# A change to a kernel

A Trainium2 kernel in raw Bass. Each change is traced through the code before it is run; then its result is given, and at the end why.

## The inputs

From the reference program:

~~~python
D_MODEL = 1024
BATCH = 1
SEQ = 128
DEPTH = 2
DEC_BATCH = 1
DEC_SEQ = 128
PAST_LEN = 128
GRID_W = 64
N_EVEN = (DEPTH + 1) // 2
N_ODD = DEPTH // 2
EPS = 1e-6
SSD_HEADS = 16
SSD_HEAD_DIM = 64
D_SSD = SSD_HEADS * SSD_HEAD_DIM
SSD_GROUPS = 2
SSD_STATE = 128
SSD_CONV = 5
SSD_CHUNK = 128
CONV_DIM = D_SSD + 2 * SSD_GROUPS * SSD_STATE
ATT_HEADS = 16
ATT_KV_HEADS = 4
ATT_REP = ATT_HEADS // ATT_KV_HEADS
ATT_HEAD_DIM = 64
D_ATT = ATT_HEADS * ATT_HEAD_DIM
ATT_KV_DIM = ATT_KV_HEADS * ATT_HEAD_DIM
WINDOW = 128
ATT_BLOCK = 128
ATT_SCALE = ATT_HEAD_DIM ** -0.5
ROPE_BASE = 10000.0
GLA_HEADS = 4
GLA_DK = D_MODEL // 2
GLA_DV = D_MODEL
GLA_HEAD_K = GLA_DK // GLA_HEADS
GLA_HEAD_V = GLA_DV // GLA_HEADS
GLA_LOWRANK = 16
GLA_GATE_NORM = 16.0
GLA_CHUNK = 64
N_EXPERT_GROUPS = 4
EXPERTS_PER_GROUP = 4
N_EXPERTS = N_EXPERT_GROUPS * EXPERTS_PER_GROUP
TOP_K = 2
D_EXPERT = 512
D_IN_EVEN = D_SSD + CONV_DIM + 2 * SSD_HEADS + D_ATT + 2 * ATT_KV_DIM
~~~

The reference program's inputs, by name, type and shape:

~~~text
x_prompt: float32 [1, 128, 1024]
x_sample: float32 [1, 128, 1024]
cache_k_attn: float32 [1, 1, 128, 4, 64]
cache_v_attn: float32 [1, 1, 128, 4, 64]
state_ssd_fwd: float32 [1, 1, 16, 64, 128]
state_ssd_bwd: float32 [1, 1, 16, 64, 128]
state_gla_fwd: float32 [1, 1, 4, 128, 256]
state_gla_bwd: float32 [1, 1, 4, 128, 256]
c: float32 [1, 1024]
c_ctx: float32 [1024]
w_ada: float32 [2, 1024, 6144]
b_ada: float32 [2, 6144]
norm_mix_w: float32 [2, 1024]
norm_ffn_w: float32 [2, 1024]
w_in_even: float32 [1, 1024, 4128]
conv_w: float32 [1, 5, 1536]
conv_b: float32 [1, 1536]
dt_bias_fwd: float32 [1, 16]
dt_bias_bwd: float32 [1, 16]
a_log_fwd: float32 [1, 16]
a_log_bwd: float32 [1, 16]
d_skip: float32 [1, 16]
ssd_norm_w: float32 [1, 1024]
attn_sink: float32 [1, 16]
w_out_even: float32 [1, 2048, 1024]
w_in_odd: float32 [1, 1024, 3104]
w_gk2_fwd: float32 [1, 16, 512]
b_gk_fwd: float32 [1, 512]
w_gk2_bwd: float32 [1, 16, 512]
b_gk_bwd: float32 [1, 512]
gla_norm_w: float32 [1, 256]
w_out_odd: float32 [1, 1024, 1024]
w_router_group: float32 [2, 1024, 4]
b_router_group: float32 [2, 4]
w_router_expert: float32 [2, 1024, 16]
b_router_expert: float32 [2, 16]
w_gate_exp: float32 [2, 16, 1024, 512]
w_up_exp: float32 [2, 16, 1024, 512]
w_down_exp: float32 [2, 16, 512, 1024]
final_norm_w: float32 [1024]
~~~

## The kernel

This version passes the check below. Parts that the changes do not touch are left out, as marked.

~~~python
from contextlib import ExitStack
import numpy as np
import concourse.bass as bass
from concourse import mybir
F32 = mybir.dt.float32
ACT = mybir.ActivationFunctionType
ALU = mybir.AluOpType
AX = mybir.AxisListType
P = 128
D = 1024
KT = D // P
T = 256
NS = 2
GRID_W = 64
# ... lines 15 to 23 left out
NE, FE = 16, 512
FT = FE // P
CHUNK = 2048
RING = 6
PER_EXPERT = 6
PAIRS = NE // 2
DEEP = 2 * PER_EXPERT
CAP = 64
PAIR_ORDER = [(a, c) for c in range(PER_EXPERT) for a in range(2)]
assert DEEP == 2 * RING and RING >= PER_EXPERT
# ... lines 34 to 39 left out
def constants():
# ... lines 41 to 46 left out
    c[MEAN_D] = 1.0 / D
    c[MEAN_V] = 1.0 / GV
    c[LE], c[GE], c[GT], c[LT] = k <= m, k >= m, k > m, k < m
    for n, cond in ((BLE, k <= m), (BGE, k >= m), (BGT, k > m), (BLT, k < m)):
        c[n] = (cond & same) / 16.0
    c[IOTA], c[IOTA + 1] = m - FAR, m + P - FAR
    quarter = 16
    inv = (np.float32(10000.0) ** (-np.arange(quarter, dtype=np.float32) / np.float32(quarter))).astype(np.float32)
    d = i % 64
    pos = np.where(d[:, None] < 32, m // GRID_W, m % GRID_W).astype(np.float32)
    ang = (pos * inv[d % quarter][:, None]).astype(np.float32)
    c[COS], c[SIN] = np.cos(ang), np.sin(ang)
    for q in range(P):
        if q % 32 < quarter:
            c[ROT][q + quarter, q] = -1.0
        else:
            c[ROT][q - quarter, q] = 1.0
    return np.ascontiguousarray(c.transpose(1, 0, 2))
DTX, DTA, DTT, DTE, DTU, DTL, DT, TE, WS = 0, 64, 128, 192, 256, 320, 384, 448, 480
CBM = 512
GSS, GRM = 400, 408
MX, NEGM, RSUM, SNKD, SNKE, RINV = 0, 16, 32, 48, 64, 80
(LG, GMAX, OHG, GEX, EPR, EL, EMX, OH1, P2, M2, OH2, DEN, GPR, LOC, EX, RMS, RTOK, CMB, VAL, VMX, SEL, RK, CNT, LBR) = \
    (0, 40, 48, 56, 64, 96, 104, 120, 128, 136, 144, 152, 156, 160, 168, 176, 180, 192, 224, 232, 256, 288, 320, 328)
HUGE = 1e30
def build(nc, A, O):
    with ExitStack() as ctx:
        def sb(name, shape):
            return ctx.enter_context(nc.sbuf_tensor(name, shape, F32))
        sems = {}
        def S(name):
            if name not in sems:
                sems[name] = ctx.enter_context(nc.semaphore(name))
            return sems[name]
        ring = sb("ring", [P, RING, CHUNK])
        cst = sb("cst", [P, NCONST, P])
        xT = sb("xT", [P, KT, T])
        hT = sb("hT", [P, KT, T])
        rows = sb("rows", [P, 2, P])
        feat = sb("feat", [P, 2 * P])
        csilu = sb("csilu", [P, KT, 32])
        mods = sb("mods", [P, 2, 48, NS])
        rstd = sb("rstd", [P, GH, T])
        conv = sb("conv", [P, CONV_TILES * (NS * (P + TAPS - 1) + T)])
        zs = sb("zs", [P, KT, T])
        yatt = sb("yatt", [P, KT, T])
        qT = sb("qT", [P, KT, T])
        kv = sb("kv", [P, NS, 512])
        xtok = sb("xtok", [P, NS, D])
        btok = sb("btok", [P, 2 * P])
        wide = sb("wide", [P, 6, 2048])
        wdt = sb("wdt", [P, KT, 32])
        wlr = sb("wlr", [P, KT, 32])
        wr = sb("wr", [P, 2, KT, 32])
        fold = sb("fold", [P, 32])
        br = sb("br", [P, 2, 20])
        dtb = sb("dtb", [P, 32])
        alog = sb("alog", [P, 32])
        dskb = sb("dskb", [P, HEADS])
        dsk = sb("dsk", [P, KT])
        sink = sb("sink", [P, HEADS])
        ckv = sb("ckv", [P, 2, 256])
        wg = sb("wg", [LOWRANK + 1, 2, 512])
        lr = sb("lr", [LOWRANK + 1, 2 * T])
        tiny = sb("tiny", [P, 1024])
        mean_row = sb("mean_row", [P, 32])
        need = ctx.enter_context(nc.sbuf_tensor("need", [P, 2], mybir.dt.int32))
        pref = sb("pref", [P, 4])
        eps = sb("eps", [P, 1])
        ps = ctx.enter_context(nc.psum_tensor("ps", [P, 8, 512], F32))
        zero = rows[:, :, :].rearrange("p a b -> p (a b)")
        def C(n):
            return cst[:, n, :]
        def W(i):
            return wide[:, i, :]
        xpf = conv[:, 0:CONV_TILES * NS * (P + TAPS - 1)]
        xpad = xpf.rearrange("p (a b c) -> p a b c", a=CONV_TILES, b=NS)
        hTf = hT[:, :, :].rearrange("p k t -> p (k t)")
        xbf = conv[:, CONV_TILES * NS * (P + TAPS - 1):]
        xbc = xbf.rearrange("p (k t) -> p k t", k=CONV_TILES)
# ... lines 127 to 133 stand in the diff
        ATT = xpf[:, 0:1024].rearrange("p (s h t) -> p s h t", s=NS, h=GH)
        ATB = xpf[:, 1024:2048].rearrange("p (s h t) -> p s h t", s=NS, h=GH)
        CT = W(0).rearrange("p (i t) -> p i t", i=PAIRS)
        DISP, DISW = W(2), W(3)
# ... lines 138 to 144 stand in the diff
        OUT_BANK = ((1, 2, 5, 6), (5, 6, 1, 2))
        STAT_BANK = {1: 0, 2: 0, 3: 0, 4: 4}
        TOK_BANK = (1, 2, 0, 3)
        TOK_ORDER = (0, 2, 1, 3)
        CT_BANK = (4, 5, 6, 4)
        O_HG = W(4)[:, 1024:1536].rearrange("p (k c) -> p k c", k=KT)
        O_ACT, O_SIL = W(5)[0:CAP, 512:1024], W(5)[0:CAP, 1024:1536]
        O_HT = W(4)[:, 1536:1792].rearrange("p (f c) -> p f c", f=FT)
        O_CT = W(5)[0:CAP, 1536:1792]
        O_DISP, O_DISW = W(5)[:, 1792:1920], W(5)[:, 1920:2048]
        O_YS = W(1)[0:CAP, 0:1024]
        def tk(s):
            return slice(s * P, (s + 1) * P)
        def heads(ap, n=HEADS):
            return ap.rearrange("p (h w) -> p h w", h=n)
        w_in = (A["w_in_even"][0], A["w_in_odd"][0])
        w_out = (A["w_out_even"][0], A["w_out_odd"][0])
        IN = ([1024 + 256 * i for i in range(6)] + [3616, 3872] + [256 * i for i in range(4)]
              + [2592 + 256 * i for i in range(4)],
              [256 * i for i in range(12)])
# ... lines 165 to 173 stand in the diff
                     ("a", 19), ("w", 15), ("a", 20), ("a", 21), ("a", 22), ("a", 23), ("o", 0), ("a", 24), ("a", 25),
                     ("a", 26), ("o", 1), ("a", 27), ("o", 2), ("a", 28), ("o", 3), ("a", 29), ("a", 30), ("a", 31)]
                  + [("o", c) for c in range(4, 8)] + [("a", i) for i in range(32, 40)]
                  + [("moe0", NE * PER_EXPERT), ("in1", len(IN[1])), ("out1", n_out), ("moe1", NE * PER_EXPERT)])
        for name, n in groups:
# ... lines 179 to 185 stand in the diff
                turn_of.append(uses[h])
                before.append(lately.get(h))
                lately[h] = at + j
            at += 1 if single else n
        for j in range(RING):
            before[pos["moe0"] + j] = pos["a", 29] if j < RING - 1 else pos["o", 7]
            before[pos["moe1"] + j] = pos["out1"] + (-1 if j < 4 else 0 if j == 4 else n_out - 1)
        def in_pos(l, j):
            return pos["in1"] + j if l else pos["w", j]
        def a_pos(i):
            return pos["a", i] if i >= 0 else pos["ada"] + KT + i
        def out_pos(c):
            return pos["out1"] + c
        def slot(n, k):
            return homes[home[n]].rearrange("p (k n) -> p k n", k=k)
        def wait_landed(pe, n, rounds=0):
            pe.wait_ge(S(f"landed{home[n]}"), rounds * 16 + 16 * turn_of[n])
        def stepper(eng, name):
            count = [0]
            def step(ins):
                count[0] += 1
                ins.then_inc(S(name), 1)
                eng.wait_ge(S(name), count[0])
            return step
        def row_order(x):
            return x.rearrange("c (p j) -> c p j", j=FT)
        def rows_of(x):
            return x.rearrange("c (j p) -> c p j", j=FT)
        AUX = {}
        for name, n in (("tok", 3), ("te", 1), ("seg", 8), ("st", 4), ("tok1", 2), ("seg1", 16), ("keys", 3)):
            for j in range(n):
                AUX[name, j] = len(AUX)
        def aux_bank(name, j):
            return 3 + AUX[name, j] % 2
        def w_bank(j):
            return 1 + (j % 4 if j < 6 else j % 2)
        GROUPS = 6
        P_EXP = [9, 18, 23, 28, 33, 38]
        def y_bank(s, h):
            return ((7, 0), (3, 4))[s][h // 2]
        def turned_bank(s, a):
            return ((5, 6), (7, 0))[s][a]
        def score_bank(g):
            return 3 if g % 2 else 5
        def group(g):
            return (8, 128, 8 * g) if g < 2 else (4, 256, 4 * (g - 2))
        def place(i, n):
            return (i % 2) * (n // 2) + i // 2
        def mm(pe, out, lhsT, rhs, first, last, shared=False):
            return pe.matmul(out, lhsT, rhs, start=first, stop=last, skip_group_check=shared)
        block = ctx.enter_context(nc.Block())
        @block.sync
        def _(sp):
            def load(n, src, k):
                sp.dma_start(slot(n, k), src).then_inc(S(f"landed{home[n]}"), 16)
            def wait_free(n):
                if before[n] is not None:
                    sp.wait_ge(S("slot_used"), before[n] + 1)
            def ada(i):
                n, (l, unit), k = a_pos(i), divmod((i + KT) // KT, 3), i % KT
                wait_free(n)
                sp.dma_start(homes[home[n]], A["w_ada"][l][k * P:(k + 1) * P, unit * UNIT:(unit + 1) * UNIT]).then_inc(S(f"landed{home[n]}"), 16)
            def out_load(c):
                n = pos["o", c]
                wait_free(n)
                load(n, w_out[0][1024 * (c // 4):1024 * (c // 4) + 1024, 256 * (c % 4):256 * (c % 4) + 256].rearrange("(k p) n -> p k n", p=P), KT)
            def w_in_load(l, j):
                n = in_pos(l, j)
                wait_free(n)
                load(n, w_in[l][:, IN[l][j]:IN[l][j] + 256].rearrange("(k p) n -> p k n", p=P), KT)
            sp.dma_start(cst[:, IDENT:MEAN_D + 1, :], A["consts"][:, IDENT:MEAN_D + 1, :]).then_inc(S("ident_in"), 16)
            for s, name in enumerate(("x_prompt", "x_sample")):
                sp.dma_start(xtok[:, s, :], A[name][0]).then_inc(S("x_in"), 16)
            for i in range(-KT, 0):
                ada(i)
            def expert(l, e, c):
# ... lines 262 to 270 stand in the diff
                elif name == "a":
                    if n == 34:
                        for m in range(RING - 1):
                            first_load(0, m)
                    if n == 38:
                        first_load(0, RING - 1)
                    ada(n)
                elif name == "o":
                    out_load(n)
            for l in range(2):
                if l:
                    for j in range(len(IN[1])):
                        w_in_load(1, j)
                    for j in range(n_out):
# ... lines 285 to 298 stand in the diff
                    sp.wait_ge(S("slot_used"), base + NE * PER_EXPERT)
                    with sp.Fori(0, NE) as e:
                        with sp.Fori(1, T // CAP) as r:
                            it = e * (T // CAP - 1) + r
                            for c in range(PER_EXPERT):
                                sp.wait_ge(S(f"o{l}_used"), it * PER_EXPERT + (c + 1 - PER_EXPERT))
                                sp.dma_start(ring[:, c, :], expert(l, e, c)).then_inc(S(f"o{l}_landed"), 16)
                    sp.wait_ge(S(f"o{l}_used"), (NE * (T // CAP - 1) + 1) * PER_EXPERT)
            for a in range(2):
                for s in range(NS):
                    sp.wait_ge(S("y_high" if a else "y_low"), s + 1)
                    sp.dma_start(O[s][0][:, 512 * a:512 * a + 512], xtok[:, s, 512 * a:512 * a + 512]).then_inc(S("y_stored"), 16)
            sp.wait_ge(S("y_stored"), 64)
        SET_UP = 7
        O_STEPS = 6
        SMALL = 16 * (7 + 8 + 2 + 1 + 4)
        PARTIAL = rstd[:, 1, :]
        @block.gpsimd
        def _(pool):
            def load(dst, src):
                pool.dma_start(dst, src).then_inc(S("small_in"), 16)
            def spread(src, n):
                return src.rearrange("(a n) -> a n", a=1).broadcast_to([P, n])
            pool.memset(wr[:, :, :, :], 0.0).then_inc(S("pad_zero"), 1)
            pool.wait_ge(S("slot_used"), KT)
            pool.memset(xpf, 0.0).then_inc(S("pad_zero"), 1)
            pool.wait_ge(S("pad_zero"), 1)
            load(wdt[:, :, :], w_in[0][:, 2560:2592].rearrange("(k p) n -> p k n", p=P))
            load(dtb[:, 0:16], spread(A["dt_bias_fwd"][0], 16))
            load(dtb[:, 16:32], spread(A["dt_bias_bwd"][0], 16))
            load(alog[:, 0:16], spread(A["a_log_fwd"][0], 16))
            load(alog[:, 16:32], spread(A["a_log_bwd"][0], 16))
            load(dskb[:, :], spread(A["d_skip"][0], 16))
            load(sink[:, :], spread(A["attn_sink"][0], 16))
            for l in range(2):
                load(wr[:, l, :, 0:4], A["w_router_group"][l].rearrange("(k p) n -> p k n", p=P))
                load(wr[:, l, :, 4:20], A["w_router_expert"][l].rearrange("(k p) n -> p k n", p=P))
                load(br[:, l, 0:4], spread(A["b_router_group"][l], 4))
                load(br[:, l, 4:20], spread(A["b_router_expert"][l], 16))
            load(ckv[:, 0, :], A["cache_k_attn"][0, 0].rearrange("t h d -> t (h d)"))
            load(ckv[:, 1, :], A["cache_v_attn"][0, 0].rearrange("t h d -> t (h d)"))
            load(wlr[:, :, :], w_in[1][:, 3072:3104].rearrange("(k p) n -> p k n", p=P))
            load(wg[0:16, 0, :], A["w_gk2_fwd"][0])
            load(wg[0:16, 1, :], A["w_gk2_bwd"][0])
            load(wg[16:17, 0, :], A["b_gk_fwd"])
            load(wg[16:17, 1, :], A["b_gk_bwd"])
            pool.wait_ge(S("dtA"), 1)
            pool.wait_ge(S("conv_done"), CONV_TILES)
            pool.wait_ge(S("consts_in"), 16)
            for n, (name, last) in enumerate((("", 0), ("seg", 3), ("seg", 7), ("seg1", 7))):
                if n:
                    pool.wait_ge(S("aux_raw"), AUX[name, last] + 1)
                a0 = DTA + 16 * n
                pool.tensor_tensor(heads(U), C(GE if n % 2 else LE)[:, None, :].broadcast_to([P, HEADS, P]),
                                   tiny[:, a0:a0 + 16][:, :, None].broadcast_to([P, HEADS, P]),
                                   ALU.mult).then_inc(S("U_ready"), 1)
            pool.wait_ge(S("proj_free"), 8)
            pool.wait_ge(S("small_in"), SMALL)
            pool.wait_ge(S("ssd_stored"), 32)
            for n, keys in enumerate((kv[:, 0, 0:256], kv[:, 1, 0:256], ckv[:, 0, :])):
                pool.tensor_copy(W(5)[:, n * 512:(n + 1) * 512].rearrange("p (j a d) -> p j a d", j=KVH, a=2),
                                 keys.rearrange("p (j d) -> p j d", j=KVH)[:, :, None, :].broadcast_to([P, KVH, 2, 64])).then_inc(S("keys_twice"), 1)
            for l in range(2):
                if l:
                    pool.wait_ge(S("gy_turned"), 4)
                    pool.wait_ge(S("mods"), 6)
                else:
                    pool.wait_ge(S("yss"), 1)
                    pool.wait_ge(S("aux_out"), len(AUX))
                    pool.wait_ge(S("mods"), 3)
                pool.tensor_copy(XG[:, :, T:T + NS], mods[:, l, 24:24 + KT, :]).then_inc(S("xg_shift"), 1)
                for k in range(KT):
                    pool.wait_ge(S("x_ready"), (2 * l + 1) * KT + k + 1)
                    pool.tensor_tensor(XG[:, k, 0:T].rearrange("p (s t) -> p s t", s=NS), xT[:, k, :].rearrange("p (s t) -> p s t", s=NS),
                                       mods[:, l, 32 + k, :][:, :, None].broadcast_to([P, NS, P]), ALU.mult).then_inc(S("xg"), 1)
                for a in range(2):
                    pool.wait_ge(S("h_mult"), 2 * l + a + 1)
                    pool.tensor_tensor(hT[:, 4 * a:4 * a + 4, tk(1)], hT[:, 4 * a:4 * a + 4, tk(1)],
                                       mods[:, l, 24 + 4 * a:28 + 4 * a, 1:2].broadcast_to([P, 4, P]), ALU.add).then_inc(S("h_sample"), 1)
            for k in range(KT):
                pool.wait_ge(S("x_ready"), 4 * KT + k + 1)
                pool.tensor_tensor(XG[:, k, 0:T], xT[:, k, :], feat[:, FINN + k:FINN + k + 1].broadcast_to([P, T]), ALU.mult).then_inc(S("xg"), 1)
        @block.tensor
        def _(pe):
            def used(ins):
                ins.then_inc(S("slot_used"), 1)
# ... lines 385 to 395 left out
            def narrow(i, w):
# ... lines 397 to 400 left out
                last.then_inc(S("parts"), 1)
            def ada(i):
# ... lines 403 to 406 left out
                for j in range(4):
                    last = mm(pe, ps[32 * j:32 * j + 32, 7, :], csilu[:, k, :], homes[home[n]][:, j * 512:(j + 1) * 512], k == 0, k == KT - 1)
# ... lines 409 to 432 left out
            def piece_by_k(n, b, i, also=None):
                wait_landed(pe, n)
                for k in range(KT):
                    wait_h(i, k)
                    if also is not None:
                        part = mm(pe, ps[32 * (k % 4):32 * (k % 4) + 32, 0, 0:T], also[:, k, :], hT[:, k, :], k < 4, k >= 4)
                        if k == KT - 1:
                            part.then_inc(S("parts"), 1)
# ... lines 441 to 443 left out
            def router_sums(l, k):
# ... lines 445 to 452 left out
                if k == KT - 1:
                    last.then_inc(S("parts"), 1)
            def half(n, b, m, src, by_token=False):
                if m == 0:
                    wait_landed(pe, n)
                for k in range(KT):
                    if n >= pos["o", 4] and n <= pos["o", 7] and m == 0:
                        pe.wait_ge(S("yatt"), GROUPS if k >= 6 else GROUPS - 1)
# ... lines 461 to 471 left out
            def even():
                def w_half(j, m):
                    if m == 0 and j >= 4:
                        pe.wait_ge(S("proj_free"), j - 3 if j < 6 else j - 1)
                    half(pos["w", j], w_bank(j), m, hT, j in (6, 7))
# ... lines 477 to 479 left out
                def out_half(c, m):
# ... lines 481 to 485 left out
                    half(pos["o", c], 0 if c < 4 else OUT_BANK[0][c - 4], m, yatt if c >= 4 else zs)
# ... lines 487 to 504 left out
                for j in range(6):
                    if j:
                        w_in(j)
                    else:
                        piece_by_k(pos["w", 0], w_bank(0), 0)
# ... lines 510 to 521 left out
                def tok(name, j, tiles, s):
                    b = aux(name, j)
                    for i, k in enumerate(tiles):
# ... lines 525 to 622 left out
                def scores(g):
# ... lines 624 to 630 left out
                    if g >= 2:
                        pe.wait_ge(S("yatt"), g - 1)
                    pe.wait_ge(S("aux_out"), len(AUX))
                    for i in range(nh):
                        h = h0 + i
                        r, j, i = 64 * (h % 2), (h // 4) * P, place(i, nh)
                        if g < 2:
                            last = mm(pe, ps[:, sb0 + i // 4, (i % 4) * P:(i % 4 + 1) * P], qT[r:r + 64, h // 2, tk(0)], KTC[r:r + 64, j:j + P], True, True)
                        else:
                            mm(pe, ps[:, sb0 + i // 2, (i % 2) * T:(i % 2) * T + P], qT[r:r + 64, h // 2, tk(1)], KTP[r:r + 64, j:j + P], True, True)
# ... lines 641 to 678 left out
                for b in range(2):
                    last = mm(pe, ps[:, 3 + b, :], C(ROT), qT[:, 4 * b:4 * b + 4, tk(1)], True, True)
# ... lines 681 to 729 left out
            def odd():
# ... lines 731 to 750 left out
                def outputs(s):
                    pe.wait_ge(S("gatt"), 2)
                    pe.wait_ge(S("state"), 6 if s else 3)
                    for h in range(GH):
# ... lines 755 to 765 left out
                        for n, (ch, q, st) in enumerate(sorted(terms, key=lambda x: x[0])):
# ... lines 767 to 835 left out
                def out(c):
                    for m in range(2):
                        half(out_pos(c), OUT_BANK[1][c], m, yatt)
# ... lines 839 to 842 left out
                out(2)
                tail(2)
                tail(3)
                out(3)
                for k in range(4, KT):
                    tail(k)
            def moe(l):
                def fill(i0, i1):
                    for i in range(i0, i1):
                        if l == 0:
                            ada(i)
                fill(32, 33)
                pe.wait_ge(S("parts_copied"), 2 * l + 2)
                for s in range(NS):
                    mm(pe, ps[:, 4, 32 * s:32 * s + 32], PARTS2[:, tk(s)], fold[:, :], True, True)
                for s in range(NS):
                    last = mm(pe, ps[:, 4, 64 + 32 * s:96 + 32 * s], PARTS2[:, T + s:T + s + 1].broadcast_to([P, P]), fold[:, :], True, True)
                last.then_inc(S("logits"), 1)
                fill(33, 34)
                spread(2 * l + 1)
                fill(34, 36)
                for n, g in enumerate(TOK_ORDER):
                    s, a = g // 2, g % 2
                    if s:
                        pe.wait_ge(S("h_sample"), 2 * l + a + 1)
                    else:
                        pe.wait_ge(S("h_prompt"), 8 * l + 4 * a + 4)
                    for k in range(4):
                        last = turn(ps[:, TOK_BANK[n], k * P:(k + 1) * P], hT[:, 4 * a + k, tk(s)])
                    last.then_inc(S("htok_raw"), 1)
                    if n == 1:
                        fill(36, 37)
                fill(37, 38)
                pe.wait_ge(S("sel"), l + 1)
                sel = [tiny[:, SEL + 16 * s:SEL + 16 * s + 16] for s in range(NS)]
                mm(pe, ps[:, 6, 0:16], C(LT), sel[0], True, True)
                mm(pe, ps[:, 6, 16:32], C(ONES), sel[0], True, False)
                mm(pe, ps[:, 6, 16:32], C(LT), sel[1], False, True)
                mm(pe, ps[:, 6, 32:48], C(ONES), sel[0], True, False)
                mm(pe, ps[:, 6, 32:48], C(ONES), sel[1], False, True).then_inc(S("rank_raw"), 1)
                fill(38, 39)
                base = pos[f"moe{l}"]
                def gate_or_up(bank, xs, n0, wait, mark, gathered=None):
                    na = len(xs)
                    for c in range(2):
                        if gathered is not None:
                            pe.wait_ge(S("hg_begun" if c == 0 else "hg"), gathered[c])
                        for a in range(na):
                            wait(n0 + c * na + a)
                        for k in range(4):
                            for a, x in enumerate(xs):
                                last = mm(pe, ps[a * CAP:(a + 1) * CAP, bank, :], x[:, 4 * c + k, :], slot(n0 + c * na + a, 4)[:, k, :],
                                          c == 0 and k == 0, c == 1 and k == 3)
                                if k == 3:
                                    mark(last)
                def down(bank, xs, n0, wait, mark):
                    na = len(xs)
                    for c in range(2):
                        for a in range(na):
                            wait(n0 + c * na + a)
                        for k in range(2):
                            for b in range(2):
                                for a, x in enumerate(xs):
                                    last = mm(pe, ps[a * CAP:(a + 1) * CAP, bank + b, :], x[:, 2 * c + k, :],
                                              slot(n0 + c * na + a, 2)[:, k, b * 512:(b + 1) * 512], c == 0 and k == 0, c == 1 and k == 1)
                                    if k == 1 and b == 1:
                                        mark(last)
                def gather(q, m, bank=0):
                    for s in range(NS):
                        if q == 0 and m == 0:
                            pe.wait_ge(S("disp"), 2 * l + s + 1)
                        for k in range(4 * m, 4 * m + 4):
                            last = mm(pe, ps[:, bank + k % 4 // 2, (k % 2) * T:(k % 2 + 1) * T], xtok[:, s, k * P:(k + 1) * P],
                                      DISP[:, q * T + s * D:(q + 1) * T + s * D], s == 0 and k % 2 == 0, s == 1, shared=True)
                    last.then_inc(S("gathered"), 1)
                def scatter(i, begin=False, end=False):
                    for m in range(KT):
                        last = mm(pe, ps[:, 4 + m // 2, (m % 2) * T:(m % 2 + 1) * T], YS[:, m * P:(m + 1) * P],
                                  CT[:, bass.ds(i, 1), :], begin and m % 2 == 0, False, shared=True)
                        if end and m % 2:
# ... lines 923 to 930 stand in the diff
                    gate_or_up(2, x, base, wait, used, (2 * l + 2, 14 * l + 2) if first else None)
                    if first:
                        if l == 0:
                            ada_turn(5)
                        pe.wait_ge(S("dispw"), l + 1)
                        turn_weights(0)
                        turn_weights(1)
                    gate_or_up(3, x, base + 4, wait, used)
                    if first:
                        turn_weights(2)
                        turn_weights(3)
                    if first:
                        pe.wait_ge(S("ct"), 4 * l + 4)
                    else:
                        pe.wait_ge(S("ys"), done * 2)
                    if not final:
                        gather(i // 2 + 1, i % 2)
                    pe.wait_ge(S("hact"), done + 1)
                    for f in range(FT):
                        last = turn(ps[:, 2, f * P:(f + 1) * P], HACT[:, f * P:(f + 1) * P])
                    last.then_inc(S("ht_raw"), 1)
                    if begin:
                        pe.wait_ge(S("mods"), 6)
                    if not first:
                        scatter(i - 1, begin)
                    pe.wait_ge(S("ht"), done + 1)
                    if not final:
                        pe.wait_ge(S("hg"), 14 * l + 2 * i + 4)
                    down(0, [HT[:, :, a * CAP:(a + 1) * CAP] for a in range(2)], base + 8, wait, used)
                def turn_weights(q):
                    if q == 3:
                        pe.wait_ge(S("ct"), 4 * l + 1)
                    for i in range(4 * q, 4 * q + 4):
                        last = turn(ps[:, CT_BANK[q], (i % 4) * P:(i % 4 + 1) * P], DISW[:, (i % 2) * D + (i // 2) * P:(i % 2) * D + (i // 2 + 1) * P])
                    last.then_inc(S("ct_raw"), 1)
                pe.wait_ge(S("htok"), 4 * l + 4)
                gather(0, 0, 2)
                gather(0, 1)
                fill(39, 40)
                for i in range(PAIRS):
                    pair(i, first=i == 0, final=i >= PAIRS - 2, begin=i == 1)
                pe.wait_ge(S("ys"), (l + 1) * PAIRS * 2)
                scatter(PAIRS - 1, end=True)
                pe.wait_ge(S("need"), l + 1)
                most = pe.value_load(need[0:1, l:l + 1], min_val=0, max_val=T)
                with pe.If(most > CAP):
                    pe.sem_inc(S(f"o{l}_used"), PER_EXPERT)
                    with pe.Fori(0, NE) as e:
                        with pe.Fori(1, T // CAP) as r:
                            it = e * (T // CAP - 1) + r
                            def wait(n):
                                pe.wait_ge(S(f"o{l}_landed"), it * (16 * PER_EXPERT))
                            def mark(ins):
                                ins.then_inc(S(f"o{l}_used"), 1)
                            pe.wait_ge(S(f"o{l}_v"), it * O_STEPS + (1 - O_STEPS))
                            for k in range(KT):
                                for s in range(NS):
                                    last = mm(pe, ps[:, 0, k * CAP:(k + 1) * CAP], xtok[:, s, k * P:(k + 1) * P],
                                              O_DISP[:, s * CAP:(s + 1) * CAP], s == 0, s == 1)
                            last.then_inc(S(f"o{l}_p"), 1)
                            for s in range(NS):
                                last = mm(pe, ps[0:CAP, 1, tk(s)], O_DISW[:, s * CAP:(s + 1) * CAP], C(IDENT), True, True)
                            last.then_inc(S(f"o{l}_p"), 1)
                            pe.wait_ge(S(f"o{l}_v"), it * O_STEPS + (3 - O_STEPS))
                            gate_or_up(2, [O_HG], 0, wait, mark)
                            gate_or_up(3, [O_HG], 2, wait, mark)
                            pe.wait_ge(S(f"o{l}_v"), it * O_STEPS + (4 - O_STEPS))
                            for f in range(FT):
                                last = mm(pe, ps[:, 1, f * CAP:(f + 1) * CAP], O_ACT[:, f * P:(f + 1) * P], cst[0:CAP, IDENT, 0:CAP], True, True)
                            last.then_inc(S(f"o{l}_p"), 1)
                            pe.wait_ge(S(f"o{l}_v"), it * O_STEPS + (5 - O_STEPS))
                            down(2, [O_HT], 4, wait, mark)
                            pe.wait_ge(S(f"o{l}_v"), it * O_STEPS)
                            for m in range(KT):
                                last = mm(pe, ps[:, 4 + m // 2, (m % 2) * T:(m % 2 + 1) * T], O_YS[:, m * P:(m + 1) * P],
                                          O_CT, False, False, shared=True)
                            last.then_inc(S(f"o{l}_p"), 1)
            pe.wait_ge(S("csilu"), 2)
            for i in range(-KT, 0):
                ada(i)
# ... lines 1011 to 1014 left out
            moe(0)
            odd()
            moe(1)
# ... lines 1018 to 1026 left out
        def _(act):
# ... lines 1028 to 1044 left out
            def norm(i):
# ... lines 1046 to 1061 left out
                if i % 2:
                    for k in range(KT):
                        act.wait_ge(S("h_mult"), i + k // 4)
# ... lines 1065 to 1076 left out
            def even():
                load(cst[:, MEAN_D + 1:, :], A["consts"][:, MEAN_D + 1:, :], "consts_in")
                for d, name in enumerate(("state_ssd_fwd", "state_ssd_bwd")):
                    load(W(2)[:, d * D:(d + 1) * D].rearrange("p (i n) -> p i n", i=8),
                         A[name][0, 0].rearrange("(i a) q n -> (a q) i n", a=2), "h0_in")
                def evac(j):
                    act.wait_ge(S("slot_used"), pos["w", j] + 1)
# ... lines 1084 to 1087 left out
                    dst, src = ((xpad[:, 2 * j:2 * j + 2, :, 2:2 + P], b.rearrange("p (a s t) -> p a s t", a=2, s=NS)) if j < 6 else
                                (kv[:, :, (j - 6) * 256:(j - 5) * 256], b2) if j < 8 else
                                (zs[:, 2 * (j - 8):2 * (j - 8) + 2, :], b2) if j < 12 else
                                (qT[:, 2 * (j - 12):2 * (j - 12) + 2, :], b2))
# ... lines 1092 to 1152 left out
                act.activation(zs[:, :, :], zs[:, :, :], ACT.Silu).then_inc(S("z_silu"), 1)
                evac(12)
                for n, dst in enumerate((KTC, KTL, KTP)):
                    aux("keys", n, dst, ACT.Copy)
                act.wait_ge(S("y_gated"), 1)
                act.activation(W(4), zs[:, :, :].rearrange("p k t -> p (k t)"), ACT.Square).then_inc(S("ysq"), 1)
# ... lines 1159 to 1178 left out
                def att_out(g):
# ... lines 1180 to 1182 left out
                    act.activation(yatt[:, k:k + n, tk(g // 2 if g < 2 else 1)], ps[:, score_bank(g), 0:n * P].rearrange("p (a t) -> p a t", a=n),
                                   ACT.Copy).then_inc(S("yatt"), 1)
# ... lines 1185 to 1204 left out
            def odd():
                for d, name in enumerate(("state_gla_fwd", "state_gla_bwd")):
                    load(W(5)[:, d * D:(d + 1) * D].rearrange("p (h v) -> p h v", h=GH),
                         A[name][0, 0].rearrange("h k v -> k h v"), "s0_in")
                def evac(j):
                    act.wait_ge(S("slot_used"), in_pos(1, j) + 1)
                    b2 = ps[:, 1 + j % 2, :].rearrange("p (a t) -> p a t", a=2)
                    dst, f = ((qT[:, 2 * j:2 * j + 2, :], ACT.Copy) if j < 2 else
                              (kv[:, :, (j - 2) * 256:(j - 1) * 256], ACT.Copy) if j < 4 else
                              (xtok[:, :, (j - 4) * 256:(j - 3) * 256], ACT.Copy) if j < 8 else
                              (zs[:, 2 * (j - 8):2 * (j - 8) + 2, :], ACT.Silu))
# ... lines 1216 to 1219 left out
                def rms(s):
                    act.wait_ge(S("gy_raw"), s + 1)
                    for h in range(GH):
                        act.activation(kvf[:, h * GV:(h + 1) * GV], ps[:, y_bank(s, h), (h % 2) * GV:(h % 2 + 1) * GV], ACT.Square,
# ... lines 1224 to 1233 left out
                for a, x in enumerate(halves):
                    act.wait_ge(S("gate_abs"), 2 * a + 2)
                    act.activation(x, x, ACT.Exp, scale=-1.0).then_inc(S("gate_exp"), 1)
                for a, x in enumerate(halves):
# ... lines 1238 to 1262 left out
            def moe(l):
                for n, g in enumerate(TOK_ORDER):
                    act.wait_ge(S("htok_raw"), 4 * l + n + 1)
# ... lines 1266 to 1271 left out
                base = pos[f"moe{l}"]
                def hg(n):
                    act.wait_ge(S("gathered"), l * PAIRS + n + 1)
                    act.activation(W(4 - n // 2 % 2)[:, (n % 2) * 1024:(n % 2) * 1024 + 512], ps[:, 0 if n else 2, :], ACT.Copy).then_inc(S("hg" if n else "hg_begun"), 1)
                def ys(i):
                    act.wait_ge(S("slot_used"), i * (2 * PER_EXPERT) + (base + 12))
                    act.activation(YS[:, 0:512], ps[:, 0, :], ACT.Copy).then_inc(S("ys"), 1)
                def pair(i, first=False, final=False):
                    done = i + (l * PAIRS)
# ... lines 1281 to 1285 left out
                    act.wait_ge(S("slot_used"), i * (2 * PER_EXPERT) + (base + 4))
# ... lines 1287 to 1292 left out
                    act.wait_ge(S("ht_raw"), done + 1)
                    act.activation(HT, ps[:, 2, :].rearrange("p (f c) -> p f c", f=FT), ACT.Copy).then_inc(S("ht"), 1)
# ... lines 1295 to 1299 left out
                for i in range(PAIRS):
                    pair(i, first=i == 0, final=i >= PAIRS - 2)
                ys(PAIRS - 1)
                act.wait_ge(S("need"), l + 1)
                most = act.value_load(need[0:1, l:l + 1], min_val=0, max_val=T)
                with act.If(most > CAP):
                    with act.Fori(1, NE * (T // CAP - 1) + 1) as it:
                        act.wait_ge(S(f"o{l}_used"), it * PER_EXPERT + 2)
                        act.activation(O_SIL, ps[0:CAP, 2, :], ACT.Silu).then_inc(S(f"o{l}_a"), 1)
            def ada_copy(unit):
                act.wait_ge(S("slot_used"), a_pos(unit * KT - 1) + 1)
# ... lines 1311 to 1314 left out
            moe(0)
# ... lines 1316 to 1318 left out
            moe(1)
            norm(4)
        @block.vector
        def _(dve):
# ... lines 1323 to 1345 left out
            def fold_copy(n):
                dve.wait_ge(S("parts"), n)
                dve.tensor_copy(PARTIAL, ps[:, 0, 0:T]).then_inc(S("parts_copied"), 1)
            def ada_copy(unit):
                dve.wait_ge(S("slot_used"), a_pos(unit * KT - 1) + 1)
# ... lines 1351 to 1391 left out
            def router_norm(l):
                dve.wait_ge(S("parts"), 2 * l + 2)
# ... lines 1394 to 1401 left out
                for a in range(2):
                    dve.wait_ge(S("xg"), 8 * l + 4 * a + 4)
                    tt(hT[:, 4 * a:4 * a + 4, :], XG[:, 4 * a:4 * a + 4, 0:T], ps[:, 5, 0:T][:, None, :].broadcast_to([P, 4, T]), ALU.mult).then_inc(S("h_mult"), 1)
# ... lines 1405 to 1429 left out
            def even():
# ... lines 1431 to 1508 left out
                tt(zs[:, :, :], zs[:, :, :], xbc[:, 0:KT, :], ALU.mult).then_inc(S("y_gated"), 1)
                ada_mods(2)
                def ssd_norm():
                    dve.wait_ge(S("yrms"), 1)
                    step(dve.reciprocal(rstd[:, 1, :], rstd[:, 1, :]))
                    for k in range(KT):
                        last = stt(zs[:, k, :], zs[:, k, :], feat[:, SSDN + k:SSDN + k + 1], rstd[:, 1, :], ALU.mult, ALU.mult)
# ... lines 1516 to 1526 left out
                def rope_q():
# ... lines 1528 to 1531 left out
                    step(tt(q8, qT[:, :, tk(1)], C(COS)[:, None, :].broadcast_to([P, KT, P]), ALU.mult))
# ... lines 1533 to 1560 left out
                def add_out(c):
                    dve.wait_ge(S("slot_used"), pos["o", c] + 1)
# ... lines 1563 to 1605 left out
            def odd():
# ... lines 1607 to 1617 left out
                for s in range(NS):
                    dve.wait_ge(S("gk_turned"), s + 1)
                    dve.tensor_copy(qT[:, 4:8, tk(s)], ps[:, (7, 0)[s], :].rearrange("p (h t) -> p h t", h=GH)).then_inc(S("gk_copied"), 1)
                dve.wait_ge(S("gk_copied"), 2)
                dve.wait_ge(S("proj_free"), 16 + 4)
                for c in range(4):
# ... lines 1624 to 1627 left out
                    step(stt(h4(3), qT[:, 0:4, tk(s)], GLA_SCALE, h4(1), ALU.mult, ALU.mult))
                    tt(h4(4), qT[:, 4:8, tk(s)], h4(2), ALU.mult).then_inc(S("qk_ready"), 1)
# ... lines 1630 to 1647 left out
                for n, (s, d, ch) in enumerate(COMBOS):
# ... lines 1649 to 1676 left out
                def gate_outputs(s, a):
                    dve.wait_ge(S("gy_turned"), 2 * s + a + 1)
                    dve.wait_ge(S("proj_free"), 28 if a else 26)
                    for v in range(2):
                        i = slice(4 * a + v, 4 * a + v + 3, 2)
                        stt(yatt[:, i, tk(s)], ps[:, turned_bank(s, a), :].rearrange("p (i t) -> p i t", i=4)[:, v:v + 3:2, :],
                            feat[:, GLAN + v:GLAN + v + 1], zs[:, i, tk(s)], ALU.mult, ALU.mult).then_inc(S("gyn"), 1)
# ... lines 1684 to 1690 left out
                for c in range(n_out):
                    dve.wait_ge(S("slot_used"), out_pos(c) + 1)
# ... lines 1693 to 1707 left out
            def moe(l):
# ... lines 1709 to 1731 left out
                base = pos[f"moe{l}"]
                def hg(n):
                    dve.wait_ge(S("gathered"), l * PAIRS + n + 1)
                    dve.tensor_copy(W(4 - n // 2 % 2)[:, (n % 2) * 1024 + 512:(n % 2) * 1024 + 1024], ps[:, 1 if n else 3, :]).then_inc(S("hg" if n else "hg_begun"), 1)
                def dispatch(e0, e1, s0, s1):
                    return tt(DISP.rearrange("p (s e c) -> p s e c", s=NS, e=NE)[:, s0:s1, e0:e1],
                              cst[:, IOTA, None, 0:CAP].broadcast_to([P, (s1 - s0) * (e1 - e0), CAP]).rearrange("p (s e) c -> p s e c", s=s1 - s0),
                              t2(RK, 16)[:, s0:s1, e0:e1, None].broadcast_to([P, s1 - s0, e1 - e0, CAP]), ALU.is_equal)
                def weighted(s):
                    return tt(DISW[:, s * D:(s + 1) * D].rearrange("p (e c) -> p e c", e=NE), DISP[:, s * D:(s + 1) * D].rearrange("p (e c) -> p e c", e=NE),
                              tiny[:, CMB + 16 * s:CMB + 16 * s + 16][:, :, None].broadcast_to([P, NE, CAP]), ALU.mult)
# ... lines 1743 to 1746 left out
                for s in range(NS):
                    step(dispatch(4, NE, s, s + 1))
# ... lines 1749 to 1765 left out
                def ys(i):
                    dve.wait_ge(S("slot_used"), i * (2 * PER_EXPERT) + (base + 12))
                    dve.tensor_copy(YS[:, 512:1024], ps[:, 1, :]).then_inc(S("ys"), 1)
                def pair(i, first=False, final=False):
                    done = i + (l * PAIRS)
                    if not first:
                        ys(i - 1)
                    dve.wait_ge(S("sil"), done + 1)
                    dve.wait_ge(S("slot_used"), i * (2 * PER_EXPERT) + (base + 8))
# ... lines 1775 to 1777 left out
                for i in range(PAIRS):
                    pair(i, first=i == 0, final=i >= PAIRS - 2)
                ys(PAIRS - 1)
                dve.wait_ge(S("need"), l + 1)
                most = dve.value_load(need[0:1, l:l + 1], min_val=0, max_val=T)
                with dve.If(most > CAP):
                    with dve.Fori(0, NE) as e:
                        with dve.Fori(1, T // CAP) as r:
# ... lines 1786 to 1798 left out
                            dve.wait_ge(S(f"o{l}_used"), it * PER_EXPERT + 4)
                            tt(rows_of(O_ACT), row_order(O_SIL), row_order(ps[0:CAP, 3, :]), ALU.mult).then_inc(S(f"o{l}_v"), 1)
                            dve.wait_ge(S(f"o{l}_p"), it * 4 + (3 - 4))
                            dve.tensor_copy(O_HT, ps[:, 1, 0:T].rearrange("p (f c) -> p f c", f=FT)).then_inc(S(f"o{l}_v"), 1)
                            dve.wait_ge(S(f"o{l}_used"), it * PER_EXPERT + PER_EXPERT)
# ... lines 1804 to 1808 left out
            moe(0)
            norm(2)
            odd()
            moe(1)
# ... lines 1813 to 1820 left out
def kernel(**inputs):
# ... lines 1822 to 1831 left out
    outs = [nc.dram_tensor(f"out_{i}_dram", shape, F32, kind="ExternalOutput").ap() for i, shape in enumerate(_OUTS)]
# ... lines 1833 to 1835 left out
~~~

## The check

Each version is built for the chip and then run in the instruction-level simulator with its race detector on. The run must end, and the outputs must be finite and agree with the reference within bounds. A version can fail by a data race, a semaphore race, a deadlock, NaN or inf, wrong values, a read of memory that it has not written, or a refusal by the build. The simulator fills memory that was never written with NaN and refuses most reads of bytes that still belong to an earlier tile.

## Change 1, to the kernel above

~~~diff
--- before.py
+++ after.py
@@ -127,7 +127,7 @@
         yaf = yatt[:, :, :].rearrange("p k t -> p (k t)")
         kvf = kv[:, :, :].rearrange("p s n -> p (s n)")
         homes = ([ring[:, i, :] for i in range(RING)] + [conv[:, i * CHUNK:(i + 1) * CHUNK] for i in range(3)]
-                 + [x[:, :, :].rearrange("p k t -> p (k t)") for x in (qT, zs, yatt)])
+                 + [x[:, :, :].rearrange("p k t -> p (k t)") for x in (qT, zs, yatt)] + [W(5), hTf])
         U = xpf[:, 0:2048]
         KTC, KTL, KTP = xpf[:, 0:512], xpf[:, 512:1024], xpf[:, 1024:1536]
         QR, KR = xpf[:, 1536:2560], xpf[:, 2560:3072]
@@ -138,7 +138,7 @@
         HG = [W(b).rearrange("p (k c) -> p k c", k=KT) for b in (4, 3)]
         YS = W(1)[:, 1024:2048]
         HACT, SIL = W(1)[:, 0:FE], W(1)[:, FE:2 * FE]
-        HT = W(5)[:, 0:FE].rearrange("p (f c) -> p f c", f=FT)
+        HT = kvf[:, 0:FE].rearrange("p (f c) -> p f c", f=FT)
         XG = wide[:, :, :].rearrange("p a n -> p (a n)")[:, 4 * 2048:4 * 2048 + KT * (T + NS)].rearrange("p (k t) -> p k t", k=KT)
         PARTS2 = rstd[:, 0:2, :].rearrange("p a t -> p (a t)")[:, 0:T + NS]
         GATT_BANK, REST_BANK = (5, 6, 7, 0), (7, 0, 3, 4)
@@ -165,9 +165,11 @@
         n_out = w_out[1].shape[0] // 256
         UNIT = 2048
         asum = rstd[:, 2:4, :].rearrange("p a t -> p (a t)")
+        HOMES = DEEP + 2
+        EXPERT_HOMES = [(RING + j) % DEEP for j in range(DEEP)] + [DEEP, DEEP + 1]
         pos, at = {}, 0
         home, turn_of, before = [], [], []
-        lately, uses, small = {}, [0] * DEEP, 0
+        lately, uses, small = {}, [0] * HOMES, 0
         groups = ([("ada", KT)] + [(x, j) for j in range(8) for x in "wa"]
                   + [("w", 8), ("a", 8), ("a", 9), ("w", 9), ("a", 10), ("a", 11), ("w", 10), ("a", 12), ("a", 13),
                      ("w", 11), ("a", 14), ("a", 15), ("w", 12), ("w", 13), ("a", 16), ("a", 17), ("w", 14), ("a", 18),
@@ -179,7 +181,7 @@
             single = len(name) == 1
             pos[(name, n) if single else name] = at
             for j in range(1 if single else n):
-                h = (RING + j) % DEEP if name[:3] == "moe" else small if small < DEEP else small % RING
+                h = EXPERT_HOMES[j % HOMES] if name[:3] == "moe" else small if small < DEEP else small % RING
                 small += name[:3] != "moe"
                 home.append(h)
                 uses[h] += 1
@@ -262,9 +264,10 @@
                 src = A[("w_gate_exp", "w_up_exp", "w_down_exp")[c // 2]][l].rearrange("e (p k) f -> p e (k f)", p=P)
                 return src[:, bass.ds(e, 1), (c % 2) * CHUNK:(c % 2 + 1) * CHUNK].rearrange("p a n -> p (a n)")
             def first_load(l, n):
-                m, (a, c) = pos[f"moe{l}"] + n, PAIR_ORDER[n]
-                wait_free(m)
-                sp.dma_start(homes[home[m]], expert(l, a, c)).then_inc(S(f"landed{home[m]}"), 16)
+                m, i, (a, c) = pos[f"moe{l}"] + n, n // DEEP, PAIR_ORDER[n % DEEP]
+                if n < DEEP:
+                    wait_free(m)
+                sp.dma_start(homes[home[m]], expert(l, 2 * i + a, c)).then_inc(S(f"landed{home[m]}"), 16)
             for name, n in groups[1:]:
                 if name == "w":
                     w_in_load(0, n)
@@ -285,14 +288,15 @@
                         wait_free(out_pos(j))
                         load(out_pos(j), w_out[1][:, 256 * j:256 * j + 256].rearrange("(k p) n -> p k n", p=P), KT)
                 base = pos[f"moe{l}"]
-                def pair_loads(i):
-                    for n, (a, c) in enumerate(PAIR_ORDER):
-                        sp.wait_ge(S("slot_used"), i * DEEP + (base + n + 1 - DEEP))
-                        sp.dma_start(homes[home[base + n]], expert(l, i * 2 + a, c)).then_inc(S(f"landed{home[base + n]}"), 16)
                 for n in sorted(range(0 if l else RING, DEEP), key=lambda n: before[base + n]):
                     first_load(l, n)
-                with sp.Fori(1, PAIRS) as i:
-                    pair_loads(i)
+                sp.wait_ge(S("parts"), 2 * l + 2)
+                first_load(l, DEEP)
+                sp.wait_ge(S("htok_raw"), 4 * l + 4)
+                first_load(l, DEEP + 1)
+                for n in range(HOMES, NE * PER_EXPERT):
+                    sp.wait_ge(S("slot_used"), base + n + 1 - HOMES)
+                    first_load(l, n)
                 sp.wait_ge(S("need"), l + 1)
                 most = sp.value_load(need[0:1, l:l + 1], min_val=0, max_val=T)
                 with sp.If(most > CAP):
@@ -923,8 +927,8 @@
                             last.then_inc(S("summed"), 1)
                 def pair(i, first=False, final=False, begin=False):
                     def wait(n):
-                        wait_landed(pe, n, i)
-                    done = i + (l * PAIRS)
+                        wait_landed(pe, n)
+                    done, base = i + l * PAIRS, pos[f"moe{l}"] + i * DEEP
                     x = [HG[i // 2 % 2][:, :, (i % 2) * P + a * CAP:(i % 2) * P + (a + 1) * CAP] for a in range(2)]
                     if not first:
                         pe.wait_ge(S("hg"), 14 * l + 2 * min(i + 1, PAIRS - 1))
~~~

### Trace

1. Hunks in order.
   - `homes` grows from 12 to 14 entries: `W(5)` is home 12 and `hTf` is home 13, both [P, 2048].
   - `HT` moves from `W(5)[:, 0:FE]` to `kvf[:, 0:FE]`.
   - `HOMES`, `EXPERT_HOMES` and `uses` are sized for 14 homes.
   - The moe home becomes `EXPERT_HOMES[j % HOMES]`.
   - `first_load` accepts any n and calls `wait_free` only for n < 12.
   - `pair_loads` and its Fori go. In their place come a wait on `parts`, load 12, a wait on `htok_raw`, load 13, then n = 14..95 behind `slot_used`.
   - PE `pair` uses a shifted `base` and `wait_landed(pe, n)` without rounds.

2. Home arithmetic. j = 0..5 gives homes 6..11, j = 6..11 gives 0..5, j = 12 gives 12, j = 13 gives 13, and j = 14 gives 6 again. The first twelve match the former mapping, so the hand-set `before` entries for j < RING still name the same buffers. The last load into home 12 is j = 82 and into home 13 is j = 83. Both belong to pair 6 (72..83), as its down slots c = 10 and 11. Each home holds 2048 fp32, which equals CHUNK, and `slot(n, 4)` and `slot(n, 2)` divide it evenly. `hTf` is defined above `homes`.

3. Reuse waits. At n = 14, SP waits for `slot_used >= base + 1`, so slot 0 is used, and both are home 6. A middle trip, n = 50, waits for base + 37, so slot 36 (50 - 14) is used. The last, n = 95, waits for base + 82, so slot 81 is used. PE marks slots in ascending order (`n0 + c * na + a`), and the Trainium skill's TensorE page says matmuls complete in program order. The count therefore names the slot.

4. Landing waits. Does `16 * turn_of[n]` match the DMA count? `uses[h]` advances once per entry and one DMA of 16 is issued per entry. A home's next DMA follows the use of its previous one, which PE had waited for, so two DMAs on one `landed` semaphore are never in flight together. The count holds in both layers.

5. PE indices. Pair i has `base = pos + 12 * i`; gate is base..base+3, up base+4..+7, down base+8..+11. For i = 7 that is 84..95. ACT and DVE keep `i * 12 + (base + 4)`, `+ 8` and `+ 12` with the unshifted base, so their values agree.

6. Could this deadlock? Pair 1 first needs slot 12. SP issues it after `parts` and slot 13 after `htok_raw`. PE raises both before any pair and without either slot. For l = 0, the wait for `a39` precedes them; PE reaches `fill(39, 40)` before the pairs, and it needs `htok`, not an expert load. No cycle appears.

7. `HT` in `kvf`. ACT writes it after `ht_raw`, and the down reads follow `ht`. In odd, ACT's `evac(2)` and `evac(3)` overwrite `kv`, each after `slot_used >= in_pos(1, j) + 1`, which follows every moe-0 down on PE. The other reads of `kv` belong to attention and GLA, ahead of that layer's pairs. The part of ACT's own code left out does not change that order. The overflow path uses `O_HT` in `W(4)`.

8. Home 13, `hT`. The last readers and writers before load 13 are DVE `h_mult`, the prompt add (`h_prompt`), pool `h_sample`, and PE's turns. The four turns wait for `h_prompt` and `h_sample`, and `htok_raw` 4l+4 comes after the last one. Gather reads `xtok` and `DISP`. Load 13 is ordered by `sp.wait_ge(S("htok_raw"), 4 * l + 4)`.

9. Home 12, `W(5)`. What lives there at the load? `XG` starts at flat column 4*2048 of `wide` and has KT*(T+NS) = 8*258 = 2064 columns. `W(4)` holds 2048 of them, so 16 spill into `W(5)[:, 0:16]`. Row k = 7 starts at 1806, and 1806 + 242 = 2048. Thus `XG[:, 7, 242:256]` is `W(5)[:, 0:14]`, and the two shift columns are `W(5)[:, 14:16]`.

10. Who reads that spill? PE's router sums do, and they finish with `parts`. DVE's `router_norm` does also: it begins with `dve.wait_ge(S("parts"), 2 * l + 2)` and later issues `tt(hT[:, 4 * a:4 * a + 4, :], XG[:, 4 * a:4 * a + 4, 0:T], ps[:, 5, 0:T]..., ALU.mult)`. With a = 1 this reads k = 4..7 and t = 0..255, including the 14 spilled columns. SP's wait is also `parts >= 2 * l + 2`, and that value precedes the DVE read.

11. Does another SP wait cover it for l = 0? SP first does `first_load(0, n)` for n = 6..11 in order of `before`. Those are ring homes 0..5, last used by a34..a39. The last wait is for a39's use. PE's `fill(39, 40)` comes after `htok >= 4`, which needs `htok_raw`, then `h_sample` 2, then `h_mult` 2. The DVE read is complete by then, so layer 0 is closed by the a39 wait.

12. The same question for l = 1. `before` for j = 0..3 is out1-1, for j = 4 out1, for j = 5 out1+n_out-1. For j = 6..11 it is the latest use of a ring home by in1 or out1. The largest wait is `slot_used >= out1 + n_out`, reached when PE ends the out projection. No ada runs in layer 1, since `fill` is guarded by `l == 0`. SP then waits for `parts >= 4` and issues the DMA into all of `W(5)`. Neither wait depends on `h_mult` 4.

13. Timing in layer 1. After `parts` = 4 DVE must still do its normalisation, await PE's spread into bank 5, and run a = 0 before a = 1. SP has already passed its slot waits and may issue as soon as `parts` is 4. The DMA writes `W(5)[:, 0:14]` with no semaphore edge to or from the DVE read. If it lands early, `hT` for the last 14 sample tokens of tile 7 takes expert weights. Reads by DVE and writes by DMA use separate SBUF ports, so no port arbitration orders them.

14. Remaining uses of `W(5)`. The overflow buffers `O_DISP` and `O_ACT` are written after `slot_used` base+96 on DVE, past slot 82. ACT's GLA state load follows its `ys(7)`. These close.

15. Ranking. The first and only fault found is the layer 1 load of slot 12 over the tail of `XG`, while DVE's second `h_mult` read is not ordered with it. It is present on every schedule as a missing edge. Layer 0, the homes, the counts and the `HT` move are expected to hold. The forecast is a data race report in SBUF between that DMA and the DVE multiply.

Verdict before the run: it fails with a data race (chance of passing: 5 in 100).

### Result

The version failed with a data race.

~~~text
RaceCondition: Single-core race (core 0)
READ(wide) without proper synchronization with prior op WRITE(wide) that updates landed12 to 112, but this READ only waited on landed12 >= 96. The prior op is SDMA packets on HWDGE queue of SP (qSPDynamicHW) engines 0,1,2,3,4,5,6,7,8,9,10,11,12,13,14,15 (#199 on engine 0).
Prior Instruction I-502 :  SP DMACopy wait:S[parts]>=4 out=[dt.float32@wide_set+10240:[[12288, 128], [1, 2048]]] in=[dt.float32@in_w_gate_exp_dram_set+9437184:[[4096, 128], [1, 2048]]] queue=qSPDynamicHW mode=Copy oob_is_err=True cce_op=AluOpType.bypass single_packet=False ant_dge_precooked=True  update:S[landed12]+=16
Current Instruction I-6169 : DVE TensorTensor wait:S[xg]>=16 out=[dt.float32@hT_set+1024:[[2048, 128], [1, 1024]]] in=[dt.float32@wide_set+9224:[[12288, 128], [258, 4], [1, 256]], dt.float32@ps_set+2560:[[4096, 128], [0, 4], [1, 256]]] op=AluOpType.mult  update:S[h_mult]++1
~~~

## Trying a fix

Steps 12 and 13 found this fault: I-502 is slot 12's layer 1 load, released by `parts` 4, and I-6169 is the a = 1 multiply reading `XG`'s tail in `W(5)`. The load must wait for `h_mult` 4, which that multiply itself raises.

~~~diff
--- before.py
+++ after.py
@@ -291,5 +291,5 @@
                 for n in sorted(range(0 if l else RING, DEEP), key=lambda n: before[base + n]):
                     first_load(l, n)
-                sp.wait_ge(S("parts"), 2 * l + 2)
+                sp.wait_ge(S("h_mult"), 2 * l + 2)
                 first_load(l, DEEP)
                 sp.wait_ge(S("htok_raw"), 4 * l + 4)
~~~

`h_mult` 2l+2 comes from the last read of the spill, and DVE reaches it only after `parts` 2l+2, so PE's router reads stay covered. No multiply needs slot 12, so no cycle appears. Later increments follow the counted ones on DVE, which keeps the wait sound. The remaining risk is a second race on `W(5)`, `hTf` or `kvf` in left-out lines that the first report hid; it looks small. Chance of passing: 88 in 100.

The patched version passed the check.

The run confirms that the wait on `h_mult` removes the reported race and that the rest of the change passes with it; the patched version was not run on a chip. It is a cure: the wait names the last reader of the spill. In layer 1, load 12 now follows both multiplies; in layer 0 the wait for a39 already ordered it so. By the printed waits, issuing load 12 behind the `htok_raw` wait would also do, since that follows `h_sample` and so `h_mult` (not run).

## Why change 1 failed

The deciding rule, from the code and the message, is that the DMA must wait on something that is ordered after the last read, as an increment raised by that read is and `parts` 4 is not. Before the change `W(5)` was no target of an expert load; in the pairs it held `HT`, written only after `ht_raw`, later than that multiply. A chip could be harmed too: the Trainium skill's SBUF page gives DMA and engines separate ports, and no semaphore orders the two here, so an early DMA can put weights into `hT` (not run).

The trace in hindsight. The forecast was right. Steps 9, 10, 12 and 13 decided it. Step 2 is false where it says "its down slots c = 10 and 11": 10 and 11 are positions in `PAIR_ORDER`, and the entries there are (0, 5) and (1, 5), so c is 5 for both. The router sums of step 10 and the spread into bank 5 of step 13 rest on left-out lines, and neither is needed for the verdict. The patched version, which differs from the failing one only in the one wait, supports the closings of landing counts, deadlock, `HT` in `kvf` and home 13.

To carry over. When a buffer becomes a DMA target, compute the flat extent of every view that may spill into it, and make the load wait on a semaphore raised by the last reader, or by something ordered after it; a count that the reader itself waits for does not order the load after the read. Check each layer separately, as an unrelated slot wait may cover only one.
